# A change to a kernel

A Trainium2 kernel in raw Bass. Each change is traced through the code before it is run; then its result is given, and at the end why.

## The inputs

From the reference program:

~~~python
D_MODEL = 1024
BATCH = 1
SEQ = 256
DEPTH = 2
N_MIXERS = 2
N_RWKV_LAYERS = (DEPTH + 1) // 2
N_ATTN_LAYERS = DEPTH // 2
RMS_EPS = 1e-6
N_MOD = 6
RWKV_HEAD = 64
RWKV_HEADS = D_MODEL // RWKV_HEAD
D_DECAY_LORA = 64
D_AAA_LORA = 64
D_GATE_LORA = 128
RWKV_GN_EPS = 64e-5
N_DIRS = 2
N_SHIFT_MIX = 6
ATTN_GROUPS = ((128, 1), (512, 4), (2048, 16))
N_GROUPS = len(ATTN_GROUPS)
ATTN_HEADS = 8
ATTN_HEAD_DIM = D_MODEL // ATTN_HEADS
QKV_WIDTH = N_GROUPS * 3 * ATTN_HEADS * ATTN_HEAD_DIM
Q_BLOCK = 64
NEG_INF = -1e30
N_EXPERT_GROUPS = 4
EXPERTS_PER_GROUP = 8
TOP_K_INNER = 2
D_EXPERT = D_MODEL // 4
PLE_DIM = 256
HEAD_DIM = 64
DIFF_HEADS = 4
DSA_HEADS = 8
IDX_HEADS = 8
IDX_DIM = 64
TOPK_MAX = 256
N_GROUPS_2 = 4
TOP_K_IN_GROUP = 2
D_EXPERT_2 = 256
ROPE_THETA = 500000.0
ROT_DIM = HEAD_DIM // 4
Q_BLOCK_2 = 128
LN_EPS = 1e-5
NEG_INF_2 = -1e30
ALPHA = (2 * DEPTH) ** 0.25
BETA = (8 * DEPTH) ** -0.25
DIFF_WIDTH = DIFF_HEADS * 2 * HEAD_DIM
def setup_inputs(seed=0):
    out = dict(first_inputs(seed))
    for name, value in second_inputs(seed + 1).items():
        if name != "x":
            out[name + "_2"] = value
    return out
def setup_inputs(seed=0):
    import zlib
    import numpy as np
    out = dict(_drawn_inputs(seed))
    spreads = {}
    factors = {'norm_tm_g': 3.221,
     'rw_ln_w': 4.915,
     'rw_ln_b': 5.738,
     'moe_router_g_b': 4.126,
     'moe_router_e_b': 4.551,
     'diff_subln_g_2': 8.0,
     'ln1_g_2': 3.022,
     'ln1_b_2': 2.935,
     'b_route_group_2': 8.0,
     'b_route_expert_2': 6.328,
     'ln2_g_2': 3.303,
     'ln2_b_2': 3.112}
    for name, (base, spread) in spreads.items():
        noise = np.random.default_rng([zlib.crc32(name.encode()), seed]).standard_normal(out[name].shape)
        drawn = base * np.exp(spread * noise) if base else spread * noise
        out[name] = __import__('jax').numpy.asarray(drawn.astype(out[name].dtype))
    for name, factor in factors.items():
        out[name] = (out[name] * factor).astype(out[name].dtype)
    return out
~~~

## The kernel

This version passes the check below. Parts that the changes do not touch are left out, as marked.

~~~python
import math
from contextlib import ExitStack
import numpy as np
import concourse.bass as bass
from concourse import mybir
F32 = mybir.dt.float32
I32 = mybir.dt.int32
ALU = mybir.AluOpType
ACT = mybir.ActivationFunctionType
X = mybir.AxisListType.X
MUL, ADD, SUB, MAX = ALU.mult, ALU.add, ALU.subtract, ALU.max
P = 128
T, D = 256, 1024
TILES = T // P
K8 = D // P
DEPTH = 2
# ... lines 17 to 24 left out
HALF = 512
HEADS, HN = 16, 64
CH = 64
# ... lines 28 to 30 left out
N_GROUPS, PER_GROUP = 4, 8
EXPERTS = N_GROUPS * PER_GROUP
F = 256
ROUNDS, WIDE = 11, 4
CAP = P // WIDE
EX = (WIDE - 1) * ROUNDS
# ... lines 37 to 49 left out
        self.sem, self.base = sem, 0
    def at(self, n):
        return self.base + n
    def close(self, n):
        self.base += n
class Chain:
    def __init__(self, sem):
        self.sem, self.n = sem, 0
    def mark(self, ins):
        self.n += 1
        ins.then_inc(self.sem, 1)
    def link(self, eng, ins):
        self.mark(ins)
        eng.wait_ge(self.sem, self.n)
class Carver:
    def __init__(self, buf, width, start=0):
        self.buf, self.width, self.at = buf, width, start
# ... lines 67 to 73 left out
def plan_streams(a):
# ... lines 75 to 80 left out
    def moe(layer, i, gate, up, down):
# ... lines 82 to 85 left out
        def first(q, ws=range(WIDE - 1)):
# ... lines 87 to 152 left out
def make_core(nc, ctx, a):
# ... lines 154 to 161 left out
    k.xT = sb("x_features", [P, K8, T])
# ... lines 163 to 175 left out
    k.ps = ctx.enter_context(nc.psum_tensor("ps", [P, 8, HALF], F32))
# ... lines 177 to 180 left out
    k.vec_chain = Chain(sem("vector_chain"))
    k.act_chain = Chain(sem("scalar_chain"))
    k.pool_chain = Chain(sem("gpsimd_chain"))
    k.small_landed, k.early_landed, k.router_landed, k.stored = (
        Signal(sem(n)) for n in ("small_landed", "early_landed", "router_landed", "stored"))
    k.pe_done, k.vec_done = Signal(sem("pe_done")), Signal(sem("vec_done"))
# ... lines 187 to 189 left out
        Signal(sem(n)) for n in ("ada_read", "ada_made", "ada_moved", "ada_rows", "lora_landed", "norm_ready", "ada_landed"))
# ... lines 191 to 193 left out
        Signal(sem(name)) for name in (
            "columns_moved", "rotated", "turned_in", "features_moved", "index_made", "index_moved", "units_scored",
            "units_scaled", "units_exp", "units_mixed", "units_turned", "units_moved", "units_valued", "units_out",
            "branch_ready"))
# ... lines 198 to 201 left out
    k.act_done, k.pool_done = Signal(sem("act_done")), Signal(sem("pool_done"))
    (k.slots_built, k.gated_built, k.taken, k.taken_act, k.taken_vec, k.turned, k.hidden_moved, k.gated_moved, k.silu_ready,
     k.hidden_ready, k.out_half, k.out_moved0, k.out_moved1) = (
        Signal(sem(name)) for name in (
            "slots_built", "gated_built", "tokens_taken", "taken_by_scalar", "taken_by_vector", "turned", "hidden_moved",
            "gated_moved", "silu_ready", "hidden_ready", "out_half", "out_moved0", "out_moved1"))
    (k.route_logits, k.route_turned, k.route_ranks, k.route_steps, k.route_exp, k.route_rows, k.route_constants,
     k.embed_turned, k.embed_ready, k.gates_ready) = (
        Signal(sem(name)) for name in (
            "route_logits", "route_turned", "route_ranks", "route_steps", "route_exponents", "route_rows", "route_constants",
            "embed_turned", "embed_ready", "gates_ready"))
# ... lines 213 to 222 left out
        Signal(sem(name)) for name in ("squares_ready", "bonus_ready", "variance_ready", "roots_ready",
                                       "output_ready"))
    k.plan, k.starts, k.stops, n = [], {}, [], 0
    k.slots, k.last, k.rounds, ring = [], [-1] * BESIDE.stop, [0] * BESIDE.stop, range(SLOTS)
    k.at, k.freed, k.turn = {}, [], {}
# ... lines 228 to 270 left out
        at, had, _ = k.slots[n]
# ... lines 272 to 290 left out
    at, _, rounds = k.slots[n]
# ... lines 292 to 295 left out
    at = k.slots[n][0] * SLOT
    return k.arena[:, at:at + per * width].rearrange("p (k n) -> p k n", k=per)
def bank(k, b, n=1):
    return k.ps[:, b:b + n, :].rearrange("p b n -> p (b n)")
def project_tokens(k, pe, units, xT, rows, width, set_, per=2, ready=None, tile_done=None, tiles=(0, 1), release=None):
# ... lines 301 to 325 left out
def project_features(k, pe, units, xT, rows, set_, ready=None, release=None):
# ... lines 327 to 360 left out
def condition_halves(k, pe, acc, bank_):
    ones = k.desc[:, PER_GROUP - 1:PER_GROUP].to_broadcast([P, 32])
    for h in range(2):
        mm = pe.matmul(k.ps[32 * h:32 * h + 32, bank_, :], ones, acc[:, h * HALF:(h + 1) * HALF], start=True, stop=True,
                       skip_group_check=True)
# ... lines 366 to 408 left out
def opening_phase(k, b):
# ... lines 410 to 434 left out
    with k.nc.Block() as block:
        @block.sync
        def _(sp):
            sp.dma_start(k.cond[:, :], a["c"].rearrange("b (p k) -> p (b k)", k=K8)).then_inc(k.stored.sem, 16)
            for tile in range(TILES):
                sp.dma_start(k.x[:, tile], a["x"][0, tile * P:(tile + 1) * P, :]).then_inc(k.router_landed.sem, 16)
# ... lines 441 to 461 left out
        def _(pe):
# ... lines 463 to 469 left out
            for m in range(4, 8):
                landed(k, pe, n0 + m)
                w = unit(k, n0 + m, D)
                for kk in range(2):
                    s = 2 * (m - 4) + kk
                    for h in range(2):
                        r = 32 * (2 * kk + h)
                        mm = pe.matmul(k.ps[r:r + 32, 5, :], k.cond[:, s:s + 1].to_broadcast([P, 32]),
                                       w[:, kk, h * HALF:(h + 1) * HALF], start=(m == 4), stop=(m == 7),
                                       skip_group_check=True)
# ... lines 480 to 489 left out
        def _(vec):
# ... lines 491 to 500 left out
            vec.wait_ge(k.router_landed.sem, k.router_landed.at(32))
# ... lines 502 to 544 left out
        def _(act):
# ... lines 546 to 562 left out
            for s in range(K8 // 2, K8):
                t = k.ps[:, s // 2, (s % 2) * T:(s % 2 + 1) * T]
                k.act_chain.mark(act.activation(k.xT[:, s, :], t, ACT.Identity, scale=k.scale_col[:, 0, s:s + 1],
                                                bias=k.mod[:, 0, s:s + 1]))
            act.wait_ge(k.act_chain.sem, k.act_chain.n)
    k.stored.close(16)
    k.router_landed.close(32)
# ... lines 570 to 580 left out
def transposes(k, pe, src, rows, bank0, cols=None):
    for s in range(rows):
        for tile in range(TILES):
            mm = pe.transpose(k.ps[:, bank0 + s // 2, (s % 2) * T + tile * P:(s % 2) * T + (tile + 1) * P],
                              src[:, tile, s:rows * P:rows], k.ident[:, :])
    return mm
def to_features_phase(k, src, dst, rows, end, norm=None, loaded=0, first=None):
# ... lines 588 to 591 left out
    with k.nc.Block() as block:
# ... lines 593 to 596 left out
        def _(act):
            if norm is not None:
# ... lines 599 to 601 left out
            for s in range(shared, rows):
                t = k.ps[:, s // 2, (s % 2) * T:(s % 2 + 1) * T]
                if norm is None:
                    k.act_chain.mark(act.activation(dst[:, s, :], t, ACT.Copy))
                else:
                    k.act_chain.mark(act.activation(dst[:, s, :], t, ACT.Identity, scale=k.scale_col[:, norm, s:s + 1],
                                                    bias=k.mod[:, 3 * norm, s:s + 1]))
            act.wait_ge(k.act_chain.sem, k.act_chain.n)
        @block.tensor
        def _(pe):
            if first is not None:
                condition_columns(k, pe, first[1], 4, 1)
            if norm is not None:
# ... lines 615 to 617 left out
            transposes(k, pe, src if norm is None else xn, rows, 0).then_inc(k.pe_done.sem, 1)
        @block.vector
        def _(vec):
            link = lambda ins: k.vec_chain.link(vec, ins)
            if norm is not None:
# ... lines 623 to 628 left out
                if first is not None:
# ... lines 630 to 637 left out
            for s in range(shared):
                t = k.ps[:, s // 2, (s % 2) * T:(s % 2 + 1) * T]
                if norm is None:
# ... lines 641 to 647 left out
    if first is not None:
        k.ada_made.close(2)
    if norm is not None:
        k.vec_done.close(2)
        k.act_done.close(1)
def residual_phase(k, name, xT, which, first=()):
    n0 = k.starts[name]
    with k.nc.Block() as block:
        @block.sync
        def _(sp):
            ahead(k, sp, n0 + 4 + 4 * len(first))
        @block.tensor
        def _(pe):
            project_tokens(k, pe, range(n0, n0 + 4), xT, K8, D, 0, tile_done=k.tile_done)
            if first:
                pe.wait_ge(k.used, n0 + 4)
            for m in range(4 * len(first)):
                pe.wait_ge(k.ada_read.sem, k.ada_read.at(m + 1))
                pe.sem_inc(k.used, 1)
                if m == 3:
                    condition_columns(k, pe, first[0], 4, 0)
        @block.vector
        def _(vec):
            link = lambda ins: k.vec_chain.link(vec, ins)
            def conditions(units):
                for m in units if first else ():
                    condition(k, link, vec, n0 + 4 + m, m % 4, first[m // 4])
# ... lines 675 to 685 left out
    k.ada_read.close(4 * len(first))
def v3(ap, a, n):
    return ap.rearrange("p (a n) -> p a n", a=a)
# ... lines 689 to 743 left out
def rwkv_project_phase(k, b):
# ... lines 745 to 750 left out
    with k.nc.Block() as block:
# ... lines 752 to 784 left out
        def _(vec):
            link = lambda ins: k.vec_chain.link(vec, ins)
            mark = k.vec_chain.mark
            h = k.xT
# ... lines 789 to 925 left out
def rwkv_mix_phase(k, b):
# ... lines 927 to 952 left out
    og = v3(k.xT[:, :, :].rearrange("p k t -> p (k t)"), TILES, D)
    n_small = 16 * len(b.later)
# ... lines 955 to 979 left out
    def masks(z):
        return tri[:, z].rearrange("p (a w) n -> p a (w n)", a=1).to_broadcast([P, 8, 2 * CH])
    def features(q):
        return slice(q * FS, (q + 1) * FS)
    def row(j, q):
        return b.ln[:, j:j + 1, features(q)].to_broadcast([P, 2 * TILES, FS])
    def per_head(ap):
        return ap.rearrange("p (h n) -> p h n", n=HN)
    def bc_head(ap, n):
        return ap.rearrange("p (h a) -> p h a", a=1).to_broadcast([P, n, HN])
    with k.nc.Block() as block:
# ... lines 991 to 999 left out
        def _(pool):
            link = lambda ins: k.pool_chain.link(pool, ins)
# ... lines 1002 to 1005 left out
        def _(pe):
# ... lines 1007 to 1047 left out
            def done(mm, z):
                mm.then_inc(k.mix_products[z].sem, 1)
            def grams(n, z, side, banks):
# ... lines 1051 to 1059 left out
                done(mm, z)
            def inverses(z, bank_, lhsT, rhs, first):
                for o in range(8):
                    for cp in range(2):
                        mm = pe.matmul(k.ps[half(cp), bank_, o * CH:(o + 1) * CH], lhsT(half(cp), o), rhs(half(cp), o),
                                       start=first and o == 0, stop=True, skip_group_check=True)
                done(mm, z)
# ... lines 1067 to 1070 left out
            def x_products(z):
# ... lines 1072 to 1075 left out
                done(mm, z)
# ... lines 1077 to 1079 left out
            def mixed_values(n, z):
# ... lines 1081 to 1087 left out
                done(mm, z)
            def solved(z):
# ... lines 1090 to 1094 left out
                done(mm, z)
            def state_terms(n, z):
                for pair in pairs:
                    for m in range(2):
                        for tile in range(TILES):
                            for term in range(2):
                                for cp, par in pair:
# ... lines 1102 to 1105 left out
                                    mm = pe.matmul(k.ps[half(par), 4 * z + 2 + cp, at:at + CH], lhsT, rhs,
                                                   start=(m == 0 and tile == 0 and term == 0), stop=True, skip_group_check=True)
                done(mm, z)
            def state_factors(z):
# ... lines 1110 to 1117 left out
                done(mm, z)
            def hop(n, z, i):
# ... lines 1120 to 1122 left out
                for m in range(2):
                    for par in range(2):
                        at = (m * TILES + tile) * CH
                        mm = pe.matmul(k.ps[half(par), 4 * z + 2 + cp, at:at + CH], phi[half(par), z, cp, m * TILES + tile],
                                       st[half(par), z, i - 1, m], start=False, stop=True, skip_group_check=True)
                done(mm, z)
            def outputs(n, z):
                reached(pe, k.factors_ready[z], 2 * (n + 1))
                for par in range(2):
                    for m in range(2):
                        for tile in range(TILES):
                            o = place_of(par, m, tile)
                            for term in range(2):
                                for cp in range(2):
# ... lines 1137 to 1139 left out
                                    mm = pe.matmul(k.ps[half(cp), 4 * z + par, at:at + CH], lhsT, rhs,
                                                   start=(m == 0 and tile == 0 and term == 0), stop=True, skip_group_check=True)
                done(mm, z)
            def state_outputs(n, z):
                reached(pe, k.state_ready[z], 3 * (n + 1))
                products(pe, z, n, Y)
                for i in range(1, CHUNKS):
                    ch = order(z)[i]
                    tile, cp = ch // 2, ch % 2
                    for m in range(2):
                        for par in range(2):
                            at = (m * TILES + tile) * CH
                            mm = pe.matmul(k.ps[half(cp), 4 * z + par, at:at + CH], out_of[half(par), z, cp, m * TILES + tile],
                                           st[half(par), z, i - 1, m], start=False, stop=True, skip_group_check=True)
                done(mm, z)
            pe.wait_ge(k.small_landed.sem, k.small_landed.at(n_small))
# ... lines 1156 to 1325 left out
        def _(vec):
            link = lambda ins: k.vec_chain.link(vec, ins)
# ... lines 1328 to 1392 left out
            def finish_extra(n):
                job_moved(vec, "bonus", 0, n)
                for z in range(2):
                    mark(vec.tensor_tensor(extra.rearrange("p (z t h n) -> p z t h n", z=2, t=TILES, n=HN)[:, z],
                                           b.v[:, :, features(n)].rearrange("p t (h n) -> p t h n", n=HN),
                                           bonus[:, n % 3, 8 * z:8 * z + 8].rearrange("p (t h a) -> p t h a", t=TILES, a=1)
                                           .to_broadcast([P, TILES, 4, HN]), MUL))
# ... lines 1400 to 1411 left out
            def bc(ap, n):
                return ap.rearrange("p (a n) -> p a n", a=1).to_broadcast([P, n, CH])
# ... lines 1414 to 1431 left out
            def move_state(n, z, i):
# ... lines 1433 to 1435 left out
                decay = pts[:, n % 2, z, ch:MC:CHUNKS].rearrange("p (m a) -> p m a", a=1).to_broadcast([P, 2, CH])
                new = k.ps[:, 4 * z + 2 + cp, 0:256].rearrange("p (m t n) -> p t m n", m=2, t=TILES)[:, tile]
                vec.tensor_tensor(st[:, z, i], new, decay, MUL).then_inc(k.state_ready[z].sem, 1)
            def move_factors(n, z):
                products(vec, z, n, G)
                both = k.ps[:, 4 * z:4 * z + 2, :].rearrange("p c (o w n) -> p c o w n", w=2, n=CH)
                one = id2.rearrange("p (c o n) -> p c o n", c=1, o=1).to_broadcast([P, 2, 4, CH])
# ... lines 1443 to 1522 left out
    k.small_landed.close(n_small)
# ... lines 1524 to 1535 left out
def router_loads(k, i):
    a = k.a
    NR = N_GROUPS + EXPERTS
    rw, rb = k.router[:, :, :], k.router_bias[:, :]
    small = []
    if i < DEPTH:
        small.append((rw[:, :, 0:N_GROUPS], a["moe_router_g"][i].rearrange("(p k) g -> p k g", k=K8)))
        small.append((rb[:, 0:N_GROUPS], a["moe_router_g_b"][i].partition_broadcast(P)))
        for g in range(N_GROUPS):
            at = N_GROUPS + g * PER_GROUP
            small.append((rw[:, :, at:at + PER_GROUP], a["moe_router_e"][i, g].rearrange("(p k) e -> p k e", k=K8)))
            small.append((rb[:, at:at + PER_GROUP], a["moe_router_e_b"][i, g].partition_broadcast(P)))
    else:
        j = i - DEPTH
        small.append((rw[:, :, 0:N_GROUPS], a["w_route_group_2"][j].rearrange("(p k) g -> p k g", k=K8)))
        small.append((rb[:, 0:N_GROUPS], a["b_route_group_2"][j].partition_broadcast(P)))
        small.append((rw[:, :, N_GROUPS:NR], a["w_route_expert_2"][j].rearrange("(p k) e -> p k e", k=K8)))
        small.append((rb[:, N_GROUPS:NR], a["b_route_expert_2"][j].partition_broadcast(P)))
    return small
def load_router(k, eng, i):
    if i < 2 * DEPTH:
        for dst, src in router_loads(k, i):
            eng.dma_start(dst, src).then_inc(k.router_landed.sem, 16)
def route_parts(k, i, logits_at, ranks_at):
    a = k.a
    first = i < DEPTH
    NR = N_GROUPS + EXPERTS
# ... lines 1563 to 1569 left out
    before, ones, weigh = (c.take(P) for _ in range(3))
# ... lines 1571 to 1576 left out
    lg = v3(c.take(TILES * NR), TILES, NR)
# ... lines 1578 to 1582 left out
    rw, rb = k.router[:, :, :], k.router_bias[:, :]
    n_small = 16 * len(router_loads(k, i))
    def last(col, n):
        return col.rearrange("p (t a) -> p t a", a=1).to_broadcast([P, TILES, n])
    def by_round(v):
        return v.rearrange("p t (w q) -> p q t w", w=WIDE - 1) if len(v.shape) == 3 else v.rearrange("p (w q) -> p q w", w=WIDE - 1)
    def each(v):
        return v3(v, 1, EX).to_broadcast([P, TILES, EX])
    assert TILES == 2, "each serves for the two slots of an expert too"
    def logits(pe):
        pe.wait_ge(k.router_landed.sem, k.router_landed.at(n_small))
        for tile in range(TILES):
            for s in range(K8):
# ... lines 1596 to 1601 stand in the diff
                mm_ = pe.transpose(k.ps[:, 4 + 2 * tile + s // 4, (s % 4) * P:(s % 4 + 1) * P],
                                   k.xT[:, s, tile * P:(tile + 1) * P], k.ident[:, :])
        mm_.then_inc(k.route_turned.sem, 1)
    def ranks(pe):
        pe.wait_ge(k.route_steps.sem, k.route_steps.at(3))
        pe.wait_ge(k.route_constants.sem, k.route_constants.at(1))
        if first:
            pe.wait_ge(k.route_rows.sem, k.route_rows.at(1))
        for n, terms in enumerate((((before, 0),), ((ones, 0), (before, 1)), ((ones, 0), (ones, 1)))):
            for m, (w, tile) in enumerate(terms):
                mm_ = pe.matmul(k.ps[:, ranks_at, n * EX:(n + 1) * EX], w, chosen[:, tile], start=(m == 0),
                                stop=(m == len(terms) - 1))
        mm_.then_inc(k.route_ranks.sem, 1)
    def start_sums(pe):
        pe.wait_ge(k.route_steps.sem, k.route_steps.at(4))
        for b in range(4):
            pe.matmul(k.ps[:, b, :], k.ident[:, :] if first else weigh, k.x[:, b // 2, (b % 2) * HALF:(b % 2 + 1) * HALF],
                      start=True, stop=True)
    def copy_rows(act):
        for tile in range(TILES):
            k.act_chain.mark(act.activation(k.xm[:, tile], k.x[:, tile].rearrange("p (m s) -> p s m", s=K8), ACT.Copy))
        act.wait_ge(k.act_chain.sem, k.act_chain.n)
# ... lines 1624 to 1631 left out
    def constants(pool):
        link = lambda ins: k.pool_chain.link(pool, ins)
        link(pool.memset(ones, 1.0))
        if not first:
# ... lines 1636 to 1639 left out
        link(pool.affine_select(out=before, in_=before, pattern=[[1, P]], compare_op=ALU.is_ge, fill=0.0, base=-1,
                                channel_multiplier=-1))
        link(pool.memset(chosen[:, :, EXPERTS:EX], 0.0))
        link(pool.memset(gates[:, :, EXPERTS:EX], 0.0))
        link(pool.iota(order_.bitcast(I32), pattern=[[1, WIDE - 1], [0, ROUNDS]], base=0, channel_multiplier=0))
# ... lines 1645 to 1649 left out
    def choose(vec):
        link = lambda ins: k.vec_chain.link(vec, ins)
        def first_best(values, best, onehot, scratch, n):
            link(vec.tensor_reduce(best, values, X, MAX))
            link(vec.tensor_tensor(scratch, values, last(best, n), ALU.is_equal))
            link(vec.tensor_tensor(scratch, scratch, v3(k.desc[:, 0:n], 1, n).to_broadcast([P, TILES, n]), MUL))
            link(vec.tensor_reduce(mm, scratch, X, MAX))
            link(vec.tensor_tensor(onehot, scratch, last(mm, n), ALU.is_equal))
        vec.wait_ge(k.route_constants.sem, k.route_constants.at(1))
        link(vec.tensor_copy(order_, order_.bitcast(I32)))
# ... lines 1660 to 1666 stand in the diff
        vec.sem_inc(k.route_steps.sem, 1)
        link(vec.tensor_tensor(tmp4, lg[:, :, N_GROUPS:NR].rearrange("p t (g e) -> p t g e", g=N_GROUPS),
                               ohg.rearrange("p t (g a) -> p t g a", a=1).to_broadcast([P, TILES, N_GROUPS, PER_GROUP]), MUL))
        link(vec.tensor_reduce(sel, tmp4.rearrange("p t g e -> p t e g"), X, ADD))
        first_best(sel, m1, oh1, s8, PER_GROUP)
        link(vec.scalar_tensor_tensor(out=e2, in0=oh1, scalar=-BIG, in1=sel, op0=MUL, op1=ADD))
        first_best(e2, m2, oh2, s8, PER_GROUP)
# ... lines 1674 to 1685 left out
        for tile in range(TILES):
            link(vec.tensor_tensor(v3(chosen[:, tile, 0:EXPERTS], N_GROUPS, PER_GROUP), group[:, tile].to_broadcast([P, N_GROUPS, PER_GROUP]),
                                   s8[:, tile:tile + 1].to_broadcast([P, N_GROUPS, PER_GROUP]), MUL))
# ... lines 1689 to 1692 left out
        for tile in range(TILES):
            link(vec.tensor_tensor(v3(gates[:, tile, 0:EXPERTS], N_GROUPS, PER_GROUP), group[:, tile].to_broadcast([P, N_GROUPS, PER_GROUP]),
                                   oh1[:, tile:tile + 1].to_broadcast([P, N_GROUPS, PER_GROUP]), MUL))
# ... lines 1696 to 1701 left out
        link(vec.scalar_tensor_tensor(out=above, in0=totals, scalar=float(WIDE), in1=order_, op0=MUL, op1=ADD))
        link(vec.tensor_reduce(largest, by_round(above), X, MAX))
        link(vec.tensor_tensor(by_round(pick), by_round(above),
                               largest.rearrange("p (q a) -> p q a", a=1).to_broadcast([P, ROUNDS, WIDE - 1]), ALU.is_equal))
# ... lines 1706 to 1712 left out
        link(vec.scalar_tensor_tensor(out=other, in0=other, scalar=float(CAP), in1=each(pick), op0=SUB, op1=MUL))
# ... lines 1714 to 1719 left out
        link(vec.tensor_tensor(over, rank, each(limit), ALU.is_ge))
        link(vec.tensor_tensor(k.over.rearrange("p e t -> p t e"), over[:, :, 0:EXPERTS], gates[:, :, 0:EXPERTS], MUL))
    def close():
        k.router_landed.close(n_small)
        for sig, n in ((k.route_logits, 1), (k.route_ranks, 1), (k.route_steps, 4), (k.route_exp, 2), (k.route_constants, 1)):
            sig.close(n)
        if first:
# ... lines 1727 to 1732 stand in the diff
def route_phase(k, i, end):
    r = route_parts(k, i, 0, 4)
    with k.nc.Block() as block:
        @block.sync
        def _(sp):
            ahead(k, sp, end)
        @block.tensor
        def _(pe):
            r.logits(pe)
# ... lines 1742 to 1755 left out
def gate_route_phase(k, i, name, ple, move, row, off):
    n0 = k.starts[name]
    r = route_parts(k, i, 0, 2)
    gates = v3(k.region[:, KEPT - TILES * D:KEPT], TILES, D)
    with k.nc.Block() as block:
        @block.sync
        def _(sp):
            ahead(k, sp, n0 + 4)
# ... lines 1764 to 1784 stand in the diff
                    act.wait_ge(k.tile_done.sem, k.tile_done.at(1))
                else:
                    used_up(k, act, n0 + 4)
                act.activation(gates[:, tile], bank(k, 4 + 2 * tile, 2), ACT.Sigmoid).then_inc(k.gates_ready.sem, 1)
        @block.gpsimd
        def _(pool):
# ... lines 1791 to 1798 stand in the diff
            vec.sem_inc(k.vec_done.sem, 1)
            r.choose(vec)
            for tile in range(TILES):
                vec.wait_ge(k.gates_ready.sem, k.gates_ready.at(tile + 1))
                k.vec_chain.link(vec, vec.tensor_tensor(ple[:, tile], ple[:, tile], gates[:, tile], MUL))
    r.close()
    k.tile_done.close(1)
    k.gates_ready.close(TILES)
# ... lines 1807 to 1814 stand in the diff
    wg, wu, wd = ((a["moe_w_gate"], a["moe_w_up"], a["moe_w_down"]) if i < DEPTH else
                  (a["w_exp_gate_2"], a["w_exp_up_2"], a["w_exp_down_2"]))
    wg = wg[j].rearrange("g e (p k) f -> (g e) p (k f)", k=K8)
    wu = wu[j].rearrange("g e (p k) f -> (g e) p (k f)", k=K8)
    wd = wd[j].rearrange("g e (p r) n -> (g e) p (r n)", r=2)
    n0 = k.starts[f"moe{i}"]
    c = Carver(k.region, k.region_w, k.moe_end)
    slots, gated = (c.take(TILES * P).rearrange("p (t w n) -> p t w n", t=TILES, w=WIDE) for _ in range(2))
# ... lines 1823 to 1828 left out
    c.at = KEPT
# ... lines 1830 to 1836 left out
        at = k.slots[k.at[f"{kind}{i}", e]][0] * SLOT
# ... lines 1838 to 1848 left out
    def column(v, q):
        return v[:, q].rearrange("p t (w n) -> p t w n", n=1).to_broadcast([P, TILES, WIDE, CAP])
# ... lines 1851 to 1855 left out
    with k.nc.Block() as block:
# ... lines 1857 to 1867 left out
        def _(pe):
            def general(e):
                pe.wait_ge(landed_, 48 * e + 48)
                pe.wait_ge(turn_, OVER_STEPS * e + 1)
                for m in range(2):
                    w = v3(over_w[:, m], K8, F)
                    for tile in range(TILES):
                        for s in range(K8):
                            mm = pe.matmul(k.ps[:, 4 + m, tile * F:(tile + 1) * F], k.xT[:, s, tile * P:(tile + 1) * P],
# ... lines 1877 to 1886 left out
                for r in range(2):
                    for tile in range(TILES):
                        for h in range(2):
                            mm = pe.matmul(k.ps[:, 2 * tile + h, :], over_hidT[:, r, tile * P:(tile + 1) * P],
                                           w[:, r, h * HALF:(h + 1) * HALF], start=False, stop=True, skip_group_check=True)
# ... lines 1892 to 1918 left out
            def first_layer(q):
# ... lines 1920 to 1925 left out
                for s in range(K8):
                    for w in range(WIDE):
                        both = (numbered[:, bass.ds(spare[q][0], 2)] if w == 0 else
                                v3(slot("g", es[min(w, len(es)) - 1], 2), 2, SLOT))
                        mm = pe.matmul(v3(k.ps[w * CAP:(w + 1) * CAP, 6, :], 2, F), xe[:, q % 2, s, w],
                                       both[:, :, s * F:(s + 1) * F], start=(s == 0), stop=(s == K8 - 1), skip_group_check=True)
                mm.then_inc(k.used, 2 * len(es))
            def second_layer(q):
# ... lines 1934 to 1940 left out
                for h in range(2):
                    for r in range(2):
                        for w in range(WIDE):
                            both = (numbered[:, bass.ds(spare[q][1], 1)].rearrange("p a (z x) -> p (a z) x", z=2) if w == 0 else
                                    v3(slot("d", es[min(w, len(es)) - 1]), 2, D))
                            mm = pe.matmul(k.ps[w * CAP:(w + 1) * CAP, 4 + h, :], hidT[:, r, w * CAP:(w + 1) * CAP],
                                           both[:, r, h * HALF:(h + 1) * HALF], start=(r == 0), stop=(r == 1),
                                           skip_group_check=True)
# ... lines 1949 to 1951 left out
            def scatter(q):
                for h, moved in enumerate((k.out_moved0, k.out_moved1)):
                    wait_pair(pe, moved, q)
                    for tile in range(TILES):
                        pe.matmul(k.ps[:, 2 * tile + h, :], gatedT[:, q % 2, tile * P:(tile + 1) * P],
                                  out[:, h * HALF:(h + 1) * HALF], start=False, stop=True, skip_group_check=True)
            take_tokens(0)
            turn(-1, False, True)
            for q in range(ROUNDS):
# ... lines 1961 to 1966 left out
                if q == 1 and extra is not None:
                    for b in range(4):
                        pe.matmul(k.ps[:, b, :], k.ident[:, :], extra[:, b // 2, (b % 2) * HALF:(b % 2 + 1) * HALF],
                                  start=False, stop=True, skip_group_check=True)
# ... lines 1971 to 1991 left out
        def _(vec):
            def general(e):
# ... lines 1994 to 1997 left out
                if i < DEPTH:
                    down = v3(over_w[:, 2], 2, D)
                    vec.tensor_tensor(down, down, k.gate_row[:, 1:2, :].to_broadcast([P, 2, D]), MUL)
                vec.tensor_tensor(over_hid, over_hid, gate.to_broadcast([P, TILES, F]), MUL).then_inc(turn_, 1)
# ... lines 2002 to 2004 left out
            def build(q):
                ids = k.places[:, 0:CAP].rearrange("p (a b n) -> p a b n", a=1, b=1).to_broadcast([P, TILES, WIDE, CAP])
# ... lines 2007 to 2021 left out
            for q in range(ROUNDS):
# ... lines 2023 to 2036 left out
                if i < DEPTH:
                    ins = vec.tensor_tensor(out[:, HALF:D], k.ps[:, 5, :], k.gate_row[:, 1, HALF:D], MUL)
                else:
                    ins = vec.tensor_copy(out[:, HALF:D], k.ps[:, 5, :])
                ins.then_inc(k.out_moved1.sem, 1)
# ... lines 2042 to 2051 left out
def moe_sums_phase(k):
    with k.nc.Block() as block:
# ... lines 2054 to 2057 left out
        def _(act):
            k.act_chain.link(act, act.activation(k.x[:, 1], bank(k, 2, 2), ACT.Copy))
def qkv_phase(k, b):
# ... lines 2061 to 2074 left out
    with k.nc.Block() as block:
# ... lines 2076 to 2082 left out
        def _(vec):
            link = lambda ins: k.vec_chain.link(vec, ins)
# ... lines 2085 to 2123 left out
        def _(pe):
# ... lines 2125 to 2136 left out
            for n, (g, j) in enumerate(jobs):
# ... lines 2138 to 2144 left out
                project(k, pe, qkv[4 * n:4 * n + 4], k.xT, K8, *args, ready=lambda u, n=n: ready(4 * n + u),
# ... lines 2146 to 2163 left out
def dilated_phase(k, b):
# ... lines 2165 to 2175 left out
    with k.nc.Block() as block:
        @block.tensor
        def _(pe):
# ... lines 2179 to 2184 left out
            def turned(h):
                for tile in range(TILES):
                    pe.wait_ge(k.scores_exp[tile].sem, k.scores_exp[tile].at(h + 1))
                    for g in range(G):
                        bank_, c0 = turned_at(tile, g)
                        for n in range(TILES):
                            mm = pe.transpose(k.ps[:, bank_, c0 + n * P:c0 + (n + 1) * P],
# ... lines 2192 to 2215 left out
        def _(act):
# ... lines 2217 to 2223 left out
            for h in range(AH):
                if h:
                    act.wait_ge(k.values_made.sem, k.values_made.at(h))
                for tile in range(TILES):
                    act.wait_ge(k.probs_turned[tile].sem, k.probs_turned[tile].at(h + 1))
                    k.act_chain.mark(act.activation(pT[:, 0:2, tile], v3(bank(k, 5 + tile), 2, T), ACT.Copy))
                k.act_chain.link(act, act.activation(pT[:, 2], v3(bank(k, 7), TILES, T), ACT.Copy))
# ... lines 2231 to 2234 left out
        def _(vec):
            link = lambda ins: k.vec_chain.link(vec, ins)
# ... lines 2237 to 2250 left out
            for h in range(AH):
# ... lines 2252 to 2255 left out
                vec.tensor_tensor(b.o[:, :, h * ADH:(h + 1) * ADH], v3(k.ps[:, 4, 0:TILES * ADH], TILES, ADH),
                                  den[:, h].rearrange("p (t a) -> p t a", a=1).to_broadcast([P, TILES, ADH]),
# ... lines 2258 to 2269 left out
def turn_normed(k, pe, scaled):
    for tile in range(TILES):
        if tile == 0:
            pe.wait_ge(k.vec_done.sem, k.vec_done.at(scaled))
        else:
            pe.wait_ge(k.act_done.sem, k.act_done.at(3))
        for s in range(K8):
# ... lines 2277 to 2304 stand in the diff
    ss = k.stat[:, 0:TILES]
    with k.nc.Block() as block:
        @block.sync
        def _(sp):
            ahead(k, sp, k.starts["win0"])
        @block.tensor
        def _(pe):
            turn_normed(k, pe, 3)
        @block.scalar
        def _(act):
# ... lines 2315 to 2319 left out
            move_normed_act(k, act, 1, 4)
        @block.vector
        def _(vec):
            link = lambda ins: k.vec_chain.link(vec, ins)
# ... lines 2324 to 2332 left out
            move_normed_vec(k, vec, 1, 4)
# ... lines 2334 to 2337 left out
def layer_norm_phase(k, gain, bias, n_used, product=None, embed=None, at=0, features=False):
# ... lines 2339 to 2343 left out
    plain = product is not None or features
    mean, var, minus = k.stat[:, 0:TILES], k.stat[:, TILES:2 * TILES], k.stat[:, 2 * TILES:2 * TILES + 1]
    def sums(tile):
        return bank(k, 2 * tile, 2) if product is None else k.x[:, tile]
    with k.nc.Block() as block:
        @block.sync
        def _(sp):
            ahead(k, sp, n_used if embed is None else embed.end)
        @block.tensor
        def _(pe):
            if product is not None:
# ... lines 2355 to 2358 left out
        def _(act):
            link = lambda ins: k.act_chain.link(act, ins)
            act.dma_start(row, gain.partition_broadcast(P)).then_inc(k.rows_landed.sem, 16)
            act.dma_start(off, bias.partition_broadcast(P)).then_inc(k.rows_landed.sem, 16)
            if product is not None:
                load_columns(k, act, (gain, bias))
            if embed is not None:
                embed.load(act)
            if product is None:
# ... lines 2368 to 2379 left out
            if features:
                move_normed_act(k, act, 2, 4)
        @block.vector
        def _(vec):
            link = lambda ins: k.vec_chain.link(vec, ins)
            mark = k.vec_chain.mark
            for tile in reversed(range(TILES)):
                if tile == 0 or product is None:
# ... lines 2388 to 2390 left out
                if product is not None and tile == 1:
# ... lines 2392 to 2394 left out
            if product is not None:
# ... lines 2396 to 2409 left out
            else:
# ... lines 2411 to 2414 left out
                link(vec.tensor_tensor(k.x[:, :, :], k.x[:, :, :], v3(off, 1, D).to_broadcast([P, TILES, D]), ADD))
            if features:
                vec.sem_inc(k.vec_done.sem, 1)
                move_normed_vec(k, vec, 2, 4)
# ... lines 2419 to 2422 left out
    if product is not None:
# ... lines 2424 to 2442 left out
def second_front_phase(k, b, i):
# ... lines 2444 to 2468 left out
    def score(tile, w=None):
        c0 = T if tile == 0 else 0
        return k.ps[:, 4:6, c0:c0 + keys(tile)] if w is None else k.ps[:, 4 + w, c0:c0 + keys(tile)]
    def weights(tile):
        return v3(k.ps[:, 7 - tile, 0:2 * keys(tile)], 2, keys(tile))
    with k.nc.Block() as block:
# ... lines 2475 to 2486 left out
        def _(pe):
            def quarter(q):
# ... lines 2489 to 2495 left out
                for kk in range(2):
                    s_ = 2 * c + kk
                    row = w[:, s_ % per]
                    for tile in range(TILES):
                        x = k.xT[:, s_, tile * P:(tile + 1) * P]
                        mm = pe.matmul(k.ps[:, 2 * (j % 2) + tile, :], x, row[:, 0:HALF], start=(s_ == 0), stop=(s_ == K8 - 1))
                        if j == 0:
                            mm = pe.matmul(k.ps[:, 4, tile * P:tile * P + width - HALF], x, row[:, HALF:width],
                                           start=(s_ == 0 and tile == 0), stop=(s_ == K8 - 1), skip_group_check=True)
                if j == 0 or c % 2:
                    mm.then_inc(k.used, 1)
            def into_features(bank0, sources):
                for g in range(0, len(sources), 2):
                    for m, src in enumerate(sources[g:g + 2]):
                        for tile in range(TILES):
                            at = m * T + tile * P
                            mm = pe.transpose(k.ps[:, bank0 + g // 2, at:at + P], src[:, tile], k.ident[:, :])
# ... lines 2513 to 2598 left out
        def _(act):
# ... lines 2600 to 2602 left out
            def columns_out(j):
                used_up(k, act, n0 + 4 + 2 * j)
                src = k.ps[:, 2 * (j % 2):2 * (j % 2) + 2, :]
                if j == 0:
                    k.act_chain.mark(act.activation(b.h[:, :, SEG["iq"]:SEG["iq"] + HALF], src, ACT.Copy))
                    n = SEG["ga"] - SEG["iq"] - HALF
                    k.act_chain.link(act, act.activation(b.h[:, :, SEG["iq"] + HALF:SEG["ga"]],
# ... lines 2610 to 2613 left out
                if c0 < SEG["ga"]:
                    ins = act.activation(b.h[:, :, c0:c0 + HALF], src, ACT.Copy)
                else:
                    g, c0 = divmod(c0 - SEG["ga"], D)
                    ins = act.activation(b.sg[:, g, :, c0:c0 + HALF], src, ACT.Sigmoid)
                ins.then_inc(k.columns_moved.sem, 1)
            def features_out(count, bank0, slot0, slots):
                for g in range(0, slots, 2):
                    n = min(2, slots - g)
                    act.wait_ge(k.turned_in.sem, k.turned_in.at(count + g // 2 + 1))
                    act.activation(b.f[:, slot0 + g:slot0 + g + n], v3(k.ps[:, bank0 + g // 2, 0:n * T], n, T),
                                   ACT.Copy).then_inc(k.features_moved.sem, 1)
            def unit_exponents(u):
                act.wait_ge(k.units_scaled.sem, k.units_scaled.at(u + 1))
                for tile in range(TILES):
                    for w in range(2):
                        k.act_chain.mark(act.activation(sc[:, tile, w, 0:keys(tile)], sc[:, tile, w, 0:keys(tile)], ACT.Exp,
                                                        bias=neg_max[:, u, tile, w:w + 1],
                                                        accum_out=den[:, u, tile, w:w + 1]))
                act.wait_ge(k.act_chain.sem, k.act_chain.n)
                act.sem_inc(k.units_exp.sem, 1)
            def unit_weights(u):
                act.wait_ge(k.units_turned.sem, k.units_turned.at(u + 1))
                n = 1 if u < DH else 2
                for tile in range(TILES):
                    k.act_chain.mark(act.activation(pT[:, tile, 0:n, 0:keys(tile)], weights(tile)[:, 0:n], ACT.Copy))
                act.wait_ge(k.act_chain.sem, k.act_chain.n)
# ... lines 2641 to 2671 left out
        def _(vec):
            link = lambda ins: k.vec_chain.link(vec, ins)
            mark = k.vec_chain.mark
            def rotate(c0, heads):
                v = b.h[:, :, c0:c0 + heads * HN].rearrange("p t (h n) -> p t h n", n=HN)
                x1, x2 = v[:, :, :, 0:R2], v[:, :, :, R2:ROT]
                cos, sin = (tab[:, :, :].rearrange("p t (a r) -> p t a r", a=1).to_broadcast([P, TILES, heads, R2])
# ... lines 2679 to 2702 left out
            def unit_scaled(u):
                hide = causal if u < DH else mask
                vec.wait_ge(k.units_scored.sem, k.units_scored.at(u + 1))
                for tile in range(TILES):
                    n = keys(tile)
                    link(vec.scalar_tensor_tensor(out=sc[:, tile, :, 0:n], in0=score(tile), scalar=scale,
                                                  in1=hide[:, tile:tile + 1, 0:n].to_broadcast([P, 2, n]), op0=MUL, op1=ADD))
# ... lines 2710 to 2725 left out
            def unit_out(u):
                vec.wait_ge(k.units_valued.sem, k.units_valued.at(u + 1))
                src = v3(k.ps[:, 7, T:2 * T], TILES, P)
                if u < DH:
                    ins = vec.tensor_copy(b.ya[:, :, u * P:(u + 1) * P], src)
                else:
                    dst = b.yb[:, :, (u - DH) * P:(u - DH + 1) * P]
                    ins = vec.tensor_tensor(dst.rearrange("p t (w n) -> p t w n", w=2),
                                            src.rearrange("p t (w n) -> p t w n", w=2),
                                            den[:, u].rearrange("p t (w a) -> p t w a", a=1).to_broadcast([P, TILES, 2, HN]),
                                            MUL)
                ins.then_inc(k.units_out.sem, 1)
# ... lines 2738 to 2752 left out
            for q in range(4, QUARTERS):
# ... lines 2754 to 2782 left out
                if q == 30:
# ... lines 2784 to 2786 left out
                    link(vec.tensor_tensor(heads_a, heads_a,
                                           rms.rearrange("p (h a) -> p h a", a=1).to_broadcast([P, TILES * DH, P]), MUL))
                    vec.wait_ge(k.early_landed.sem, k.early_landed.at(16))
                    link(vec.tensor_tensor(heads_a, heads_a, v3(gain, 1, P).to_broadcast([P, TILES * DH, P]), MUL))
# ... lines 2791 to 2825 left out
def second_layer_phases(k, i):
# ... lines 2827 to 2832 left out
    def merge(block, first, end):
        @block.vector
        def _(vec):
            link = lambda ins: k.vec_chain.link(vec, ins)
            used_up(k, vec, first)
# ... lines 2838 to 2864 left out
    def move(act):
        used_up(k, act, p0 + 2)
        k.act_chain.link(act, act.activation(ple, v3(bank(k, 4, 4), TILES, D), ACT.Copy))
# ... lines 2868 to 2877 left out
def build(nc, a, out, upto=None):
    with ExitStack() as ctx:
# ... lines 2880 to 2884 left out
        for i in range(DEPTH):
            if i == 0:
                def mix():
# ... lines 2888 to 2894 left out
                    k.first = (k.region[:, 2 * D:3 * D], k.region[:, 3 * D:4 * D])
                    residual_phase(k, "rwo", k.mixT, 0, first=k.first)
                    k.stops.pop(0)
                phase("rwkv", mix)
            else:
                def mix():
                    b = Core()
                    to_features_phase(k, k.x, k.xT, K8, k.starts["qkv"], norm=0)
# ... lines 2903 to 2909 left out
            def moe(i=i):
                to_features_phase(k, k.x, k.xT, K8, k.starts[f"moe{i}"], norm=1, first=k.first if i == 0 else None)
# ... lines 2912 to 2943 left out
~~~

## The check

Each version is built for the chip and then run in the instruction-level simulator with its race detector on. The run must end, and the outputs must be finite and agree with the reference within bounds. A version can fail by a data race, a semaphore race, a deadlock, NaN or inf, wrong values, a read of memory that it has not written, or a refusal by the build. The simulator fills memory that was never written with NaN and refuses most reads of bytes that still belong to an earlier tile. The race detector takes semaphore waits and drains, with what follows from them, as order. Queue order serves between TensorE's matmuls and transposes, except in the row-tile case below; on another engine it does not order a compute instruction's write after an earlier compute instruction's read, whatever the distance. It also counts as data races, when nothing orders them, two engines on one PSUM bank and 32-partition quadrant, reads included; two matmuls from different row tiles of one tiling mode into one bank and quadrant; and two Pool instructions in which different Q7 cores both read or both write the same 16 partitions, the cores being counted from each operand's start partition. A wait on an engine's compute instruction covers its earlier compute instructions. Most reads of SBUF or PSUM bytes last written under another tensor's name are refused, padding included.

## Change 1, to the kernel above

~~~diff
--- before.py
+++ after.py
@@ -1596,6 +1596,18 @@
                 mm_ = pe.matmul(k.ps[:, logits_at + tile, 0:NR], k.xT[:, s, tile * P:(tile + 1) * P], rw[:, s],
                                 start=(s == 0), stop=(s == K8 - 1))
         mm_.then_inc(k.route_logits.sem, 1)
+    def logits_in_turn(pe, bank_):
+        pe.wait_ge(k.router_landed.sem, k.router_landed.at(n_small))
+        for n in range(K8 // 2):
+            if n % 2 == 0:
+                pe.wait_ge(k.vec_done.sem, k.vec_done.at(n + 2))
+            else:
+                pe.wait_ge(k.act_done.sem, k.act_done.at(n + 1))
+            for s in (2 * n, 2 * n + 1):
+                for tile in range(TILES):
+                    mm_ = pe.matmul(k.ps[:, bank_, tile * CH:tile * CH + NR], k.xT[:, s, tile * P:(tile + 1) * P], rw[:, s],
+                                    start=(s == 0 and tile == 0), stop=(s == K8 - 1), skip_group_check=True)
+        mm_.then_inc(k.route_logits.sem, 1)
     def turn_rows(pe):
         for tile in range(TILES):
             for s in range(K8):
@@ -1660,7 +1672,9 @@
         link(vec.memset(order_[:, EXPERTS:EX], -1.0))
         vec.wait_ge(k.route_logits.sem, k.route_logits.at(1))
         vec.wait_ge(k.router_landed.sem, k.router_landed.at(n_small))
-        link(vec.tensor_tensor(lg, k.ps[:, logits_at:logits_at + TILES, 0:NR], v3(rb, 1, NR).to_broadcast([P, TILES, NR]), ADD))
+        got = (k.ps[:, logits_at:logits_at + TILES, 0:NR] if first else
+               v3(k.ps[:, logits_at, 0:TILES * CH], TILES, CH)[:, :, 0:NR])
+        link(vec.tensor_tensor(lg, got, v3(rb, 1, NR).to_broadcast([P, TILES, NR]), ADD))
         lgg = lg[:, :, 0:N_GROUPS]
         first_best(lgg, m0, ohg, s4, N_GROUPS)
         link(vec.tensor_tensor(eg, lgg, last(m0, N_GROUPS), SUB))
@@ -1727,6 +1741,7 @@
             k.route_turned.close(1)
             k.route_rows.close(1)
     r = Core()
+    r.logits_in_turn = logits_in_turn
     r.logits, r.turn_rows, r.ranks, r.start_sums, r.copy_rows, r.move_rows = logits, turn_rows, ranks, start_sums, copy_rows, move_rows
     r.exponents, r.constants, r.choose, r.close = exponents, constants, choose, close
     return r
@@ -1764,21 +1779,18 @@
         @block.tensor
         def _(pe):
             transposes(k, pe, k.x, K8, 0).then_inc(k.pe_done.sem, 1)
-            pe.wait_ge(k.vec_done.sem, k.vec_done.at(1))
-            pe.wait_ge(k.act_done.sem, k.act_done.at(1))
-            r.logits(pe)
-            pe.wait_ge(k.act_done.sem, k.act_done.at(2))
+            r.logits_in_turn(pe, 0)
+            pe.wait_ge(k.act_done.sem, k.act_done.at(K8 // 2 + 1))
             project_tokens(k, pe, range(n0, n0 + 4), k.xT, K8, D, 1, tile_done=k.tile_done,
                            ready=lambda u: r.ranks(pe) if u == 2 else None)
             r.start_sums(pe)
         @block.scalar
         def _(act):
-            move_normed_act(k, act, 2, 0)
-            act.sem_inc(k.act_done.sem, 1)
+            move_normed_act(k, act, 2, 0, done=k.act_done)
             move(act)
             act.sem_inc(k.act_done.sem, 1)
             r.exponents(act)
-            act.wait_ge(k.vec_done.sem, k.vec_done.at(2))
+            act.wait_ge(k.vec_done.sem, k.vec_done.at(K8 // 2 + 1))
             r.copy_rows(act)
             for tile in range(TILES):
                 if tile == 0:
@@ -1791,8 +1803,7 @@
             r.constants(pool)
         @block.vector
         def _(vec):
-            move_normed_vec(k, vec, 2, 0)
-            vec.sem_inc(k.vec_done.sem, 1)
+            move_normed_vec(k, vec, 2, 0, done=k.vec_done)
             vec.wait_ge(k.rows_landed.sem, k.rows_landed.at(32))
             for v, op in ((row, MUL), (off, ADD)):
                 k.vec_chain.link(vec, vec.tensor_tensor(k.x[:, :, :], k.x[:, :, :], v3(v, 1, D).to_broadcast([P, TILES, D]), op))
@@ -1807,8 +1818,8 @@
     k.rows_landed.close(32)
     k.columns_landed.close(32)
     k.pe_done.close(1)
-    k.vec_done.close(2)
-    k.act_done.close(2)
+    k.vec_done.close(K8 // 2 + 1)
+    k.act_done.close(K8 // 2 + 1)
 def experts_phase(k, i, extra=None):
     a = k.a
     j = i % DEPTH
@@ -2277,28 +2288,36 @@
             mm = pe.transpose(k.ps[:, 4 + s // 2, (s % 2) * T + tile * P:(s % 2) * T + (tile + 1) * P],
                               k.x[:, tile, s:K8 * P:K8], k.ident[:, :])
     mm.then_inc(k.pe_done.sem, 1)
-def move_normed_act(k, act, n, bank0):
+def move_normed_act(k, act, n, bank0, done=None):
     act.wait_ge(k.columns_landed.sem, k.columns_landed.at(16 * n))
     act.wait_ge(k.pe_done.sem, k.pe_done.at(1))
-    for s in range(K8 // 2, K8):
+    for s in range(K8 // 2, K8) if done is None else (2, 3, 6, 7):
         t = k.ps[:, bank0 + s // 2, (s % 2) * T:(s % 2 + 1) * T]
         if n == 2:
             ins = act.activation(k.xT[:, s, :], t, ACT.Identity, scale=k.scale_col[:, 0, s:s + 1], bias=k.scale_col[:, 1, s:s + 1])
         else:
             ins = act.activation(k.xT[:, s, :], t, ACT.Copy, scale=k.scale_col[:, 0, s:s + 1])
-        k.act_chain.mark(ins)
-    act.wait_ge(k.act_chain.sem, k.act_chain.n)
-def move_normed_vec(k, vec, n, bank0):
+        if done is None:
+            k.act_chain.mark(ins)
+        else:
+            ins.then_inc(done.sem, 1)
+    if done is None:
+        act.wait_ge(k.act_chain.sem, k.act_chain.n)
+def move_normed_vec(k, vec, n, bank0, done=None):
     vec.wait_ge(k.columns_landed.sem, k.columns_landed.at(16 * n))
     vec.wait_ge(k.pe_done.sem, k.pe_done.at(1))
-    for s in range(K8 // 2):
+    for s in range(K8 // 2) if done is None else (0, 1, 4, 5):
         t = k.ps[:, bank0 + s // 2, (s % 2) * T:(s % 2 + 1) * T]
         if n == 2:
             ins = vec.tensor_scalar(k.xT[:, s, :], t, k.scale_col[:, 0, s:s + 1], k.scale_col[:, 1, s:s + 1], MUL, ADD)
         else:
             ins = vec.tensor_scalar(k.xT[:, s, :], t, k.scale_col[:, 0, s:s + 1], None, MUL)
-        k.vec_chain.mark(ins)
-    vec.wait_ge(k.vec_chain.sem, k.vec_chain.n)
+        if done is None:
+            k.vec_chain.mark(ins)
+        else:
+            ins.then_inc(done.sem, 1)
+    if done is None:
+        vec.wait_ge(k.vec_chain.sem, k.vec_chain.n)
 def rms_rows_phase(k, gain):
     c = Carver(k.region, k.region_w)
     sq = c.take(D)
~~~

### Trace

1. Hunks in order:
 - `logits_in_turn`: new router product into one bank at columns `tile * CH`, waiting on `vec_done` and `act_done` per pair of features.
 - `choose`: the read of the logits becomes `got`, with two layouts selected by `first`.
 - `r.logits_in_turn` is exported.
 - `gate_route_phase`, PE: the waits at(1)/at(1) and `r.logits` give way to `r.logits_in_turn(pe, 0)`. The later wait becomes `act_done.at(K8 // 2 + 1)`.
 - Same phase, scalar and vector: moves take `done=`, their single increments go, and the act wait becomes `vec_done.at(5)`.
 - Closes: both become 5.
 - `move_normed_act`/`move_normed_vec`: with `done`, feature lists (2,3,6,7) and (0,1,4,5), with a per-instruction increment instead of chain marks and the closing wait.

2. Trip counts of the new waits. Vector order is s = 0,1,4,5, so `vec_done` reads 2 after s=1 and 4 after s=5. Scalar order is s = 2,3,6,7, so `act_done` reads 2 after s=3 and 4 after s=7. In `logits_in_turn`:
 - n=0 waits vec at(2) and uses s=0,1.
 - n=1 waits act at(2) and uses s=2,3.
 - n=2 waits vec at(4) and uses s=4,5.
 - n=3 waits act at(4) and uses s=6,7.
 Every `xT[:, s]` that PE reads is written by the engine it waits for. The two lists together cover 0..7 once.

3. Can PE collide with the moves in PSUM? `transposes(k, pe, k.x, K8, 0)` puts s in bank s // 2: bank 0 holds 0,1; bank 1 holds 2,3; bank 2 holds 4,5; bank 3 holds 6,7. Vector reads banks 0 and 2, scalar reads banks 1 and 3. The first logits matmul writes bank 0, after `vec_done.at(2)`, which is vector's completion of both reads of bank 0. All later logits matmuls also go to bank 0, while vector is in bank 2 and scalar in 1 or 3. The old layout with tile 1 in bank 1 would have met scalar's reads; the single bank avoids that. Vector and scalar never share a bank either.

4. Accumulation bits. Only s=0, tile=0 has `start`. The Trainium skill's PSUM page says such a matmul clears the bits of the whole 2 KiB bank over the quadrants written; M is 128, so all four. The fp32 transposes had set bits in bank 0; these go. Tile 1's s=0 matmul, at columns 64..99 without start, finds clear bits and overwrites; s=1..7 add. Tile 0 occupies columns 0..35, disjoint from 64..99. No second start hits bank 0 until `start_sums`. The interleaved groups carry `skip_group_check=True`, the idiom `second_front_phase` uses for bank 4.

5. Does the reader match the layout? `v3(k.ps[:, logits_at, 0:TILES * CH], TILES, CH)[:, :, 0:NR]` is [P,2,36] with starts 0 and 64, step 1 inside; `logits_at` is 0 from `route_parts(k, i, 0, 2)`, equal to `bank_` 0. The gaps 36..63 are not read. It is a single PSUM input on vector beside the SBUF bias, which is legal. It follows `route_logits.at(1)`, raised by the last matmul (s=7, tile=1), and PE matmuls complete in order.

6. Is `first` false in this phase and true wherever `r.logits` is still used? The phase never calls `turn_rows`, whose signals are closed only under `if first:`, and it copies rows with `copy_rows`; both agree with i >= DEPTH. The callers of `route_phase` and of `gate_route_phase` are in left-out lines. The printed structure points to the consistent split, with no line contradicting it.

7. Fifth increments. Scalar: four activations give 4, then `move(act)`, then `act.sem_inc(k.act_done.sem, 1)` gives 5. Could the sequencer's increment overtake an activation's? `move` ends in `k.act_chain.link`, which waits for an activation issued after all four, and a wait on an engine's compute instruction covers its earlier compute instructions. So 5 is last. Vector: after the moves come two linked `tensor_tensor` on `k.x`, then `vec.sem_inc`. The links put it after all four moves. Neither wait can be met by another set of increments.

8. Removed waits. The old chain waits at the end of the two moves protected the single increments and whatever followed on the same engine.
 - Vector next: rows wait, then an in-place write of `k.x`. The moves do not touch `k.x`; PE's transposes of it are covered by `pe_done.at(1)`, which vector awaited.
 - Scalar next: `move` reads banks 4 to 7 and writes `ple`, apart from `xT` and banks 1 and 3.
 Vector's later scratch writes in `choose` come after the links. `scale_col` has no printed writer in this phase.

9. Projection. `project_tokens(..., 1, ...)` needs all `xT` and `ple`'s banks free. PE has already waited vec 4 and act 4 through the logits, and waits act 5, which is past `move`'s read of banks 4..7. Bank 2 for `ranks` was last read by vector at s=5, covered by vec at(4); bank 1 and bank 3 for `start_sums` by act at(4). Bank 0's logits are read by a linked vector instruction before the `route_steps` increments that `start_sums` awaits.

10. `copy_rows` waits `vec_done.at(5)`, the old at(2) point, after both row operations; value 4 does not satisfy it.

11. Deadlock? PE's transposes raise `pe_done`; both movers need only that and the columns; PE then needs their counts. `move` waits `used_up(k, act, p0 + 2)`, whose producers are partly unseen, but PE waited for the same move before its projection in the old order too, and nothing of the old PE work before it is moved after it. The router wait uses the same `n_small`. No cycle appears.

12. Closes: vector 4+1=5, scalar 4+1=5, matching `K8 // 2 + 1`. Other callers (`rms_rows_phase`, `layer_norm_phase`) pass no `done` and keep `range` order, marks and waits; their signals are unaffected. `for s in A if done is None else B:` parses as a conditional iterable.

13. New operands: lhsT `xT[:, s, 128 tokens]`, rhs `rw[:, s]` of 36 columns, output 36 fp32 columns in one bank, K and M both 128. These are the shapes of the old matmul at another offset. The sums run over the same s order, so the values agree.

14. Weighing. The riskiest access is the start matmul into bank 0 while the moves still run; `pe.wait_ge(k.vec_done.sem, k.vec_done.at(n + 2))` together with the regrouped lists closes it. The remaining doubt is the unseen callers in step 6. The forecast is that the version passes.

Verdict before the run: it passes the check (chance of passing: 93 in 100).

### Result

The version passed the check. It also gave the right result on a Trainium2 chip.

## Why change 1 passed

A near version failed with a data race:

~~~text
PsumBankConflict: PSUM bank conflict (core 0): Activation READ(ps) and the earlier DVE READ(ps) both use PSUM bank 0, partitions 0-31, and nothing orders them: the earlier instruction is DVE instruction #1192 and engine Activation is only synchronized with DVE instructions through #1191.
[cut]
~~~

From that version to this one:

~~~diff
--- before.py
+++ after.py
@@ -1600,6 +1600,8 @@
         pe.wait_ge(k.router_landed.sem, k.router_landed.at(n_small))
         for n in range(K8 // 2):
-            pe.wait_ge(k.vec_done.sem, k.vec_done.at(n + 1))
-            pe.wait_ge(k.act_done.sem, k.act_done.at(n + 1))
+            if n % 2 == 0:
+                pe.wait_ge(k.vec_done.sem, k.vec_done.at(n + 2))
+            else:
+                pe.wait_ge(k.act_done.sem, k.act_done.at(n + 1))
             for s in (2 * n, 2 * n + 1):
                 for tile in range(TILES):
@@ -2290,5 +2292,5 @@
     act.wait_ge(k.columns_landed.sem, k.columns_landed.at(16 * n))
     act.wait_ge(k.pe_done.sem, k.pe_done.at(1))
-    for s in range(K8 // 2, K8) if done is None else range(1, K8, 2):
+    for s in range(K8 // 2, K8) if done is None else (2, 3, 6, 7):
         t = k.ps[:, bank0 + s // 2, (s % 2) * T:(s % 2 + 1) * T]
         if n == 2:
@@ -2305,5 +2307,5 @@
     vec.wait_ge(k.columns_landed.sem, k.columns_landed.at(16 * n))
     vec.wait_ge(k.pe_done.sem, k.pe_done.at(1))
-    for s in range(K8 // 2) if done is None else range(0, K8, 2):
+    for s in range(K8 // 2) if done is None else (0, 1, 4, 5):
         t = k.ps[:, bank0 + s // 2, (s % 2) * T:(s % 2 + 1) * T]
         if n == 2:
~~~

The likeliest place to break is the split of the eight moves. `transposes(k, pe, k.x, K8, 0)` puts feature s in bank `s // 2`, so each bank holds two features. The lists `(0, 1, 4, 5)` and `(2, 3, 6, 7)` give vector banks 0 and 2 and scalar banks 1 and 3, so no bank is read by both engines.

The near version used `range(0, K8, 2)` and `range(1, K8, 2)`. Feature 0 (vector) and feature 1 (scalar) then both sit in bank 0, and both engines start after the same `pe_done` wait. The message names that pair of engines and that bank: an Activation read and an earlier DVE read of bank 0, partitions 0-31, unordered. It does not print the instructions' operands, so features 0 and 1 are likely, not named.

The rule comes from the message and from the Trainium skill's PSUM page: two engines may not use one bank and quadrant at once, reads against reads included.

The new waits follow the lists. Pair n=0 needs `vec_done.at(2)` before its `start` matmul overwrites bank 0, which is after both vector reads of it. Later pairs also write only bank 0, which neither mover reads any more.

The trace in hindsight. The forecast was right. Step 3 decided it: it places features by bank and states "Vector and scalar never share a bank either", the property the near version lacks. Step 14 ranked the `start` matmul in bank 0 as riskiest; the near run failed on the movers' own reads, which step 3 had covered in that one sentence. The counts hold: two and four moves per wait, five at each close, logits at columns 0 to 35 and 64 to 99. Step 6 rested on left-out callers, and step 11 on partly unseen producers of `used_up`; the pass settles both for this run, and the right result on the chip agrees.

To carry over. When per-feature work on PSUM is split between two engines, map each feature to its bank and check that no bank and quadrant is shared by unordered accesses, reads included. Then recount the waits of any matmul that reuses one of those banks.
